# A change to a kernel

A Trainium2 kernel in Tile. Each change is traced through the code before it is run; then its result is given, and at the end why.

## The inputs

From the reference program:

~~~python
D_MODEL = 2048
BATCH = 1
SEQ = 256
DEPTH = 2
N_A_LAYERS = DEPTH // 2
N_B_LAYERS = DEPTH - N_A_LAYERS
CHUNK = 128
A_EXPAND = 2
A_WIDTH = A_EXPAND * D_MODEL
A_GROUPS = 8
A_GROUP_DIM = A_WIDTH // A_GROUPS
B_HEADS = 16
B_HEAD_DIM = D_MODEL // B_HEADS
B_WIDTH = B_HEADS * B_HEAD_DIM
Q_BLOCK = 128
DN_ALPHA = (2.0 * DEPTH) ** 0.25
DN_BETA = (8.0 * DEPTH) ** -0.25
LN_EPS = 1e-5
kernel_name = "yoco_gmlp_stickbreaking_deepnorm"
_drawn_inputs = setup_inputs
def setup_inputs(seed: int = 0) -> dict:
    key = jax.random.key(seed)
    ks = jax.random.split(key, 16)
    f32 = jnp.float32
    x = jax.random.normal(ks[0], (BATCH, SEQ, D_MODEL), f32)
    a_w_in = jax.random.normal(ks[1], (N_A_LAYERS, D_MODEL, 3 * A_WIDTH), f32) * D_MODEL ** -0.5
    a_b_in = 0.02 * jax.random.normal(ks[2], (N_A_LAYERS, 3 * A_WIDTH), f32)
    a_vln_g = 1.0 + 0.02 * jax.random.normal(ks[3], (N_A_LAYERS, A_WIDTH), f32)
    a_vln_b = 0.02 * jax.random.normal(ks[4], (N_A_LAYERS, A_WIDTH), f32)
    a_w_s = jax.random.normal(ks[5], (N_A_LAYERS, A_GROUPS, CHUNK, CHUNK), f32) * CHUNK ** -0.5
    a_b_s = 1.0 + 0.02 * jax.random.normal(ks[6], (N_A_LAYERS, A_GROUPS, CHUNK), f32)
    a_w_out = jax.random.normal(ks[7], (N_A_LAYERS, A_WIDTH, D_MODEL), f32) * (A_WIDTH ** -0.5 * DN_BETA)
    kv_w = jax.random.normal(ks[8], (D_MODEL, 2 * B_WIDTH), f32) * D_MODEL ** -0.5
    b_w_in = jax.random.normal(ks[9], (N_B_LAYERS, D_MODEL, 2 * B_WIDTH), f32) * D_MODEL ** -0.5
    b_w_out = jax.random.normal(ks[10], (N_B_LAYERS, B_WIDTH, D_MODEL), f32) * (B_WIDTH ** -0.5 * DN_BETA)
    ln_g = 1.0 + 0.02 * jax.random.normal(ks[11], (DEPTH, D_MODEL), f32)
    ln_b = 0.02 * jax.random.normal(ks[12], (DEPTH, D_MODEL), f32)
    return {"x": x, "a_w_in": a_w_in, "a_b_in": a_b_in, "a_vln_g": a_vln_g, "a_vln_b": a_vln_b,
            "a_w_s": a_w_s, "a_b_s": a_b_s, "a_w_out": a_w_out, "kv_w": kv_w,
            "b_w_in": b_w_in, "b_w_out": b_w_out, "ln_g": ln_g, "ln_b": ln_b}
def setup_inputs(seed=0):
    import zlib
    import numpy as np
    out = dict(_drawn_inputs(seed))
    spreads = {}
    factors = {'a_b_in': 8.0, 'a_vln_g': 8.0, 'a_vln_b': 8.0, 'a_b_s': 8.0}
    for name, (base, spread) in spreads.items():
        noise = np.random.default_rng([zlib.crc32(name.encode()), seed]).standard_normal(out[name].shape)
        drawn = base * np.exp(spread * noise) if base else spread * noise
        out[name] = __import__('jax').numpy.asarray(drawn.astype(out[name].dtype))
    for name, factor in factors.items():
        out[name] = (out[name] * factor).astype(out[name].dtype)
    return out
~~~

## The kernel

This version passes the check below.

~~~python
from contextlib import ExitStack
import concourse.bass as bass
import concourse.tile as tile
from concourse import mybir
from concourse.masks import make_identity
from concourse._compat import with_exitstack
F32 = mybir.dt.float32
F32R = mybir.dt.float32r
AF = mybir.ActivationFunctionType
ALU = mybir.AluOpType
PSUM = bass.MemoryType.PSUM
P = 128
D = 2048
S = 256
NTOK = S // P
AW = 4096
G = 8
NT = 512
KD = D // P
KA = AW // P
HEADS = 16
HPT = NT // P
ALPHA = 4.0 ** 0.25
EPS = 1e-5
SCALE = float(P) ** -0.5
CK = 2
WB = 5
TAIL = 7
WARM = 8
@with_exitstack
def trunk_kernel(ctx, tc, x, xT, w_in, b_in, vln_g, vln_b, w_sT, b_sT, w_out, kv_w, bw_in, bw_out, ln_g, ln_b, out):
    nc = tc.nc
    const = ctx.enter_context(tc.tile_pool(name="const", bufs=1))
    wraw = ctx.enter_context(tc.tile_pool(name="wraw", bufs=5))
    wspl = ctx.enter_context(tc.tile_pool(name="wspl", bufs=WB))
    big = ctx.enter_context(tc.tile_pool(name="big", bufs=20))
    bcp = ctx.enter_context(tc.tile_pool(name="bcp", bufs=3))
    small = ctx.enter_context(tc.tile_pool(name="small", bufs=4))
    ps_acc = ctx.enter_context(tc.tile_pool(name="ps_acc", bufs=4, space=PSUM))
    ps_aux = ctx.enter_context(tc.tile_pool(name="ps_aux", bufs=4, space=PSUM))
    uid = [0]
    def nm(s):
        uid[0] += 1
        return f"{s}_{uid[0]}"
    def big_tile(shape, dt, s):
        return big.tile(shape, dt, tag="big", name=nm(s))
    def aux(s):
        return ps_aux.tile([P, NT], F32, tag="aux", name=nm(s))
    def bcast(row, q=nc.gpsimd):
        t = bcp.tile([P, NT], F32, tag="bc", name=nm("bc"))
        q.dma_start(t, row.partition_broadcast(P))
        return t
    def split(hi, lo, src):
        nc.scalar.copy(hi, src)
        nc.vector.tensor_tensor(out=lo, in0=src, in1=hi.bitcast(F32), op=ALU.subtract)
    def mm3(acc, ah, al, bh, bl, start, stop, **kw):
        nc.tensor.matmul(acc, lhsT=ah, rhs=bh, start=start, stop=False, **kw)
        nc.tensor.matmul(acc, lhsT=ah, rhs=bl, start=False, stop=False, **kw)
        nc.tensor.matmul(acc, lhsT=al, rhs=bh, start=False, stop=stop, **kw)
    ident = const.tile([P, P], F32, name="ident")
    make_identity(nc, ident)
    zrow = big_tile([P, NT], F32, "zrow")
    nc.vector.memset(zrow, 0.0)
    eps_t = const.tile([P, 1], F32, name="eps_t")
    nc.vector.memset(eps_t, EPS)
    lut = small.tile([P, 1], F32, tag="lut", name="lut", bufs=1)
    nc.scalar.activation(lut, eps_t, AF.Gelu_apprx_tanh)
    wz = big_tile([P, NT], F32R, "wz")
    nc.vector.tensor_copy(wz, zrow)
    warm = aux("warm")
    for i in range(WARM):
        nc.tensor.matmul(warm, lhsT=wz[:, 0:P], rhs=wz, start=(i == 0), stop=(i == WARM - 1))
    xTh = const.tile([P, KD, S], F32R, name="xTh")
    xTl = const.tile([P, KD, S], F32R, name="xTl")
    def load_chunk(wv, c, col0, spill=False, ahead=None):
        r = wraw.tile([P, CK, NT], F32, tag="raw", name=nm("raw"))
        src = wv[:, c * CK : (c + 1) * CK, col0 : col0 + NT]
        if not ahead:
            nc.sync.dma_start(r, src)
        if spill:
            wh, wl = big_tile([P, CK, NT], F32R, "wh"), big_tile([P, CK, NT], F32R, "wl")
        else:
            wh = wspl.tile([P, CK, NT], F32R, tag="wh", name=nm("wh"))
            wl = wspl.tile([P, CK, NT], F32R, tag="wl", name=nm("wl"))
        if ahead:
            for j in range(CK):
                ahead(j - CK)
                nc.sync.dma_start(r[:, j, :], src[:, j, :])
                split(wh[:, j, :], wl[:, j, :], r[:, j, :])
        else:
            split(wh, wl, r)
        return wh, wl
    def gemm(w, col0, nk, stat, evac, tail=0, head=0, ahead=None, halves=False):
        accs = [ps_acc.tile([P, NT], F32, tag="acc", name=nm("acc")) for _ in range(NTOK)]
        wv = w.rearrange("(k p) n -> p k n", p=P)
        nch = nk // CK
        wh, wl = [None] * nch, [None] * nch
        def load(c):
            halve = halves and c == 0
            if ahead and not halve:
                ahead(c)
            wh[c], wl[c] = load_chunk(wv, c, col0, spill=nch - tail <= c < nch - WB, ahead=ahead if halve else None)
        def use(c, toks):
            for j in range(CK):
                k = c * CK + j
                sh, sl = stat(k)
                for tok in toks:
                    ts = slice(tok * P, (tok + 1) * P)
                    mm3(accs[tok], sh[:, ts], sl[:, ts], wh[c][:, j, :], wl[c][:, j, :],
                        start=(k == 0), stop=(k == nk - 1))
        both = list(range(NTOK))
        for c in range(head):
            load(c)
            use(c, [0])
        for c in range(head):
            use(c, [1])
        for c in range(head, nch - tail):
            load(c)
            use(c, both)
        for c in range(nch - tail, nch):
            load(c)
            use(c, [0])
        if tail:
            evac(0, accs[0])
            for c in range(nch - tail, nch):
                use(c, [1])
            evac(1, accs[1])
        else:
            for tok in both:
                evac(tok, accs[tok])
    def rsqrt_var(mv, s):
        ve = small.tile([P, 1], F32, tag="ve", name=nm("ve"))
        nc.vector.tensor_scalar(out=ve, in0=mv[:, 1:2], scalar1=EPS, scalar2=None, op0=ALU.add)
        sd = small.tile([P, 1], F32, tag="sd", name=nm("sd"))
        nc.scalar.activation(sd, ve, AF.Sqrt)
        y0 = small.tile([P, 1], F32, tag="y0", name=nm("y0"))
        nc.vector.reciprocal(y0, sd)
        t = small.tile([P, 1], F32, tag="nt", name=nm("nt"))
        nc.vector.tensor_scalar(out=t, in0=y0, scalar1=y0, scalar2=ve, op0=ALU.mult, op1=ALU.mult)
        t2 = small.tile([P, 1], F32, tag="nt2", name=nm("nt2"))
        nc.vector.tensor_scalar(out=t2, in0=t, scalar1=-0.5, scalar2=1.5, op0=ALU.mult, op1=ALU.add)
        y1 = small.tile([P, 1], F32, tag="y1", name=nm(s))
        nc.vector.tensor_tensor(out=y1, in0=y0, in1=t2, op=ALU.mult)
        return y1
    def aggregate(stats, s):
        mv = small.tile([P, 2], F32, tag="mv", name=nm("mv"))
        nc.vector.bn_aggr(mv, stats)
        return mv, rsqrt_var(mv, s)
    def ln_apply(dst, src, mv, rstd, g, b):
        nc.vector.scalar_tensor_tensor(out=dst, in0=src, scalar=mv[:, 0:1], in1=g, op0=ALU.subtract, op1=ALU.mult)
        nc.vector.scalar_tensor_tensor(out=dst, in0=dst, scalar=rstd, in1=b, op0=ALU.mult, op1=ALU.add)
    xTv = xT.rearrange("(k p) t -> p k t", p=P)
    def load_xT(a, b, q):
        xr = big_tile([P, b - a, S], F32, "xTr")
        q.dma_start(xr, xTv[:, a:b, :])
        for i in range(a, b, 2):
            e = min(i + 2, b)
            split(xTh[:, i:e, :], xTl[:, i:e, :], xr[:, i - a : e - a, :])
    def xstat(k):
        return xTh[:, k, :], xTl[:, k, :]
    def x_ahead(c):
        if c < 0:
            load_xT(c + CK, c + CK + 1, nc.scalar)
        else:
            load_xT(c * CK, (c + 1) * CK, nc.sync)
    vt = []
    vstats = const.tile([P, NTOK, G, 6], F32, name="vstats")
    for n in range(G):
        v = big_tile([P, NTOK, NT], F32, "v")
        vt.append(v)
        bias = []
        def ahead(c, n=n, bias=bias):
            if n == 0:
                x_ahead(c)
            if c == 5:
                bias.append(bcast(b_in[AW + n * NT : AW + (n + 1) * NT], nc.sync))
        def evac_v(tok, acc, v=v, bias=bias, n=n):
            nc.vector.tensor_tensor(out=v[:, tok, :], in0=acc, in1=bias[0], op=ALU.add)
            nc.scalar.activation(v[:, tok, :], v[:, tok, :], AF.Gelu_apprx_tanh)
            nc.vector.bn_stats(vstats[:, tok, n, :], v[:, tok, :])
        gemm(w_in, AW + n * NT, KD, xstat, evac_v, ahead=ahead, halves=n == 0)
    wsh = big_tile([P, G, P], F32R, "wsh")
    wsl = big_tile([P, G, P], F32R, "wsl")
    wsr = big_tile([P, G, P], F32, "wsr")
    nc.sync.dma_start(wsr, w_sT.rearrange("g s t -> s g t"))
    nc.gpsimd.affine_select(out=wsr, in_=wsr, pattern=[[0, G], [1, P]], base=0, channel_multiplier=-1,
                            compare_op=ALU.is_ge, fill=0.0)
    split(wsh, wsl, wsr)
    bs = const.tile([P, G], F32, name="bs")
    nc.sync.dma_start(bs, b_sT)
    vmv, vrs = [], []
    for tok in range(NTOK):
        m, r = aggregate(vstats[:, tok, :, :], f"vrs{tok}")
        m2 = const.tile([P, 2], F32, name=f"vmv{tok}")
        r2 = const.tile([P, 1], F32, name=f"vrstd{tok}")
        nc.vector.tensor_copy(m2, m)
        nc.vector.tensor_copy(r2, r)
        vmv.append(m2)
        vrs.append(r2)
    zTh, zTl = [], []
    for n in range(G):
        gam = bcast(vln_g[n * NT : (n + 1) * NT])
        bet = bcast(vln_b[n * NT : (n + 1) * NT])
        v = vt[n]
        vh = big_tile([P, NTOK, NT], F32R, "vh")
        vl = big_tile([P, NTOK, NT], F32R, "vl")
        for tok in range(NTOK):
            ln_apply(v[:, tok, :], v[:, tok, :], vmv[tok], vrs[tok], gam, bet)
            split(vh[:, tok, :], vl[:, tok, :], v[:, tok, :])
        u = big_tile([P, NTOK, NT], F32, "u")
        ubias = bcast(b_in[n * NT : (n + 1) * NT])
        def evac_u(tok, acc, u=u, bias=ubias, vh=vh, vl=vl, n=n):
            nc.vector.tensor_tensor(out=u[:, tok, :], in0=acc, in1=bias, op=ALU.add)
            nc.scalar.activation(u[:, tok, :], u[:, tok, :], AF.Gelu_apprx_tanh)
            mp = aux("mix")
            mm3(mp, wsh[:, n, :], wsl[:, n, :], vh[:, tok, :], vl[:, tok, :], True, True)
            nc.vector.scalar_tensor_tensor(out=u[:, tok, :], in0=mp, scalar=bs[:, n : n + 1], in1=u[:, tok, :],
                                           op0=ALU.add, op1=ALU.mult)
        gemm(w_in, n * NT, KD, xstat, evac_u)
        gt = big_tile([P, NTOK, NT], F32, "g")
        gbias = bcast(b_in[2 * AW + n * NT : 2 * AW + (n + 1) * NT])
        def evac_g(tok, acc, gt=gt, bias=gbias, u=u):
            nc.vector.tensor_tensor(out=gt[:, tok, :], in0=acc, in1=bias, op=ALU.add)
            nc.scalar.activation(gt[:, tok, :], gt[:, tok, :], AF.Silu)
            nc.vector.tensor_tensor(out=gt[:, tok, :], in0=gt[:, tok, :], in1=u[:, tok, :], op=ALU.mult)
        gemm(w_in, 2 * AW + n * NT, KD, xstat, evac_g)
        zh = big_tile([P, HPT, S], F32R, "zh")
        zl = big_tile([P, HPT, S], F32R, "zl")
        zTh.append(zh)
        zTl.append(zl)
        for half in range(2):
            tp = aux("ztp")
            for kk in range(2):
                for tok in range(NTOK):
                    c = (2 * half + kk) * P
                    nc.tensor.transpose(out=tp[:, (kk * NTOK + tok) * P : (kk * NTOK + tok + 1) * P],
                                        in_=gt[:, tok, c : c + P], identity=ident)
            hs = slice(2 * half, 2 * half + 2)
            split(zh[:, hs, :], zl[:, hs, :], tp.rearrange("p (k t) -> p k t", k=2))
    def residual_gemm(w, nk, stat, rt, layer, finish):
        stats = [small.tile([P, 4, 6], F32, tag=f"st{tok}", name=nm("st"), bufs=1) for tok in range(NTOK)]
        gb = []
        for n in range(4):
            last = n == 3
            def evac(tok, acc, n=n, last=last):
                r = rt[n][:, tok, :]
                with tc.high_priority():
                    nc.vector.scalar_tensor_tensor(out=r, in0=r, scalar=ALPHA, in1=acc, op0=ALU.mult, op1=ALU.add)
                    nc.vector.bn_stats(stats[tok][:, n, :], r)
                    if last:
                        mv, rstd = aggregate(stats[tok], "lrs")
                        finish(tok, mv, rstd, gb)
            if last:
                for m in range(4):
                    cs = slice(m * NT, (m + 1) * NT)
                    lt = big_tile([P, 2, NT], F32, "lgb")
                    g, b = lt[:, 0, :], lt[:, 1, :]
                    nc.gpsimd.dma_start(g, ln_g[layer, cs].partition_broadcast(P))
                    nc.gpsimd.dma_start(b, ln_b[layer, cs].partition_broadcast(P))
                    gb.append((g, b))
            gemm(w, n * NT, nk, stat, evac, tail=TAIL if last else 0)
    xv = x.rearrange("(c p) n -> p c n", p=P)
    rt = []
    for n in range(4):
        r = big_tile([P, NTOK, NT], F32, "r")
        nc.gpsimd.dma_start(r, xv[:, :, n * NT : (n + 1) * NT])
        rt.append(r)
    def finish1(tok, mv, rstd, gb):
        for m in range(4):
            g, b = gb[m]
            r = rt[m][:, tok, :]
            ln_apply(r, r, mv, rstd, g, b)
            tp = aux("xtp")
            for kk in range(4):
                nc.tensor.transpose(out=tp[:, kk * P : (kk + 1) * P], in_=r[:, kk * P : (kk + 1) * P], identity=ident)
            ks, ts = slice(4 * m, 4 * m + 4), slice(tok * P, (tok + 1) * P)
            split(xTh[:, ks, ts], xTl[:, ks, ts], tp.rearrange("p (k t) -> p k t", k=4))
    def zstat(k):
        return zTh[k // HPT][:, k % HPT, :], zTl[k // HPT][:, k % HPT, :]
    residual_gemm(w_out, KA, zstat, rt, 0, finish1)
    ntri = const.tile([P, P], F32R, name="ntri")
    nones = const.tile([P, P], F32R, name="nones")
    tri_f = small.tile([P, P], F32, tag="trif", name="tri_f", bufs=1)
    nc.vector.memset(tri_f, -1.0)
    nc.vector.tensor_copy(nones, tri_f)
    nc.gpsimd.affine_select(out=tri_f, in_=tri_f, pattern=[[-1, P]], base=0, channel_multiplier=1,
                            compare_op=ALU.is_ge, fill=0.0)
    nc.vector.tensor_copy(ntri, tri_f)
    att = ctx.enter_context(tc.tile_pool(name="att", bufs=1))
    SC = S + P
    zero = att.tile([P, P], F32, name="zero")
    nc.vector.memset(zero, 0.0)
    def padded(s):
        t = att.tile([P, NT], F32R, name=s)
        nc.vector.tensor_copy(t[:, 0:P], zero)
        return t
    sps = [(padded(f"sph{i}"), padded(f"spl{i}")) for i in range(2)]
    wts = [(padded(f"wth{i}"), padded(f"wtl{i}")) for i in range(HPT)]
    def scratch(s):
        return bcp.tile([P, NT], F32, tag="bc", name=nm(s))
    def diag(t):
        d = t[:, 0:S].rearrange("p (c w) -> p c w", w=P)
        nc.gpsimd.affine_select(out=d, in_=d, pattern=[[0, 2], [1, P]], base=-1, channel_multiplier=-1,
                                compare_op=ALU.is_ge, fill=0.0)
    kw = dict(skip_group_check=True)
    def gemm_T(w, col0, evac):
        accs = [ps_acc.tile([P, NT], F32, tag="acc", name=nm("acc")) for _ in range(2)]
        wv = w.rearrange("(k p) n -> p k n", p=P)
        for c in range(KD // CK):
            wh, wl = load_chunk(wv, c, col0)
            for i in range(HPT):
                o = accs[i // 2][:, (i % 2) * S : (i % 2 + 1) * S]
                for j in range(CK):
                    k = c * CK + j
                    cs = slice(i * P, (i + 1) * P)
                    mm3(o, wh[:, j, cs], wl[:, j, cs], xTh[:, k, :], xTl[:, k, :],
                        start=(k == 0 and i % 2 == 0), stop=(k == KD - 1), **kw)
        for i in range(2):
            evac(slice(2 * i, 2 * i + 2), accs[i].rearrange("p (h t) -> p h t", h=2))
    def scores(h, qT, kT):
        (qh, ql), (kh, kl) = qT, kT
        zp = aux("zp")
        mm3(zp[:, 0:S], kh[:, h, P:S], kl[:, h, P:S], qh[:, h, :], ql[:, h, :], True, False, **kw)
        mm3(zp[:, S : 2 * S], kh[:, h, 0:P], kl[:, h, 0:P], qh[:, h, :], ql[:, h, :], False, False, **kw)
        z = zp[:, P:NT]
        sp = scratch("sp")[:, 0:SC]
        nc.scalar.activation(sp, z, AF.Abs)
        nc.scalar.activation(sp, sp, AF.Exp, scale=-1.0)
        nc.scalar.activation(sp, sp, AF.Ln, bias=1.0)
        nc.vector.scalar_tensor_tensor(out=sp, in0=z, scalar=0.0, in1=sp, op0=ALU.max, op1=ALU.add)
        diag(sp)
        sph, spl = sps[h % 2]
        split(sph[:, P:NT], spl[:, P:NT], sp)
        for s_ in (sph, spl):
            nc.tensor.matmul(z, lhsT=ntri, rhs=s_[:, P:NT], start=False, stop=False, **kw)
        for s_ in (sph, spl):
            nc.tensor.matmul(zp[:, S : 2 * S], lhsT=nones, rhs=s_[:, 0:S], start=False, stop=s_ is spl, **kw)
        w = scratch("w")[:, 0:SC]
        nc.scalar.activation(w, z, AF.Exp)
        diag(w)
        wh, wl = wts[h]
        split(wh[:, P:NT], wl[:, P:NT], w)
    def weighted(i, v, sg, z2h, z2l):
        vh, vl = v
        op = aux("op")
        for hh in range(2):
            h = 2 * i + hh
            wh, wl = wts[h]
            hs = slice(h * P, (h + 1) * P)
            o = op[:, hh * S : (hh + 1) * S]
            mm3(o, vh[:, 0, hs], vl[:, 0, hs], wh[:, S:NT], wl[:, S:NT], hh == 0, False, **kw)
            mm3(o, vh[:, 1, hs], vl[:, 1, hs], wh[:, 0:S], wl[:, 0:S], False, hh == 1, **kw)
        z2 = scratch("z2").rearrange("p (h t) -> p h t", h=2)
        i2 = slice(2 * i, 2 * i + 2)
        nc.vector.tensor_tensor(out=z2, in0=op.rearrange("p (h t) -> p h t", h=2), in1=sg[:, i2, :], op=ALU.mult)
        split(z2h[:, i2, :], z2l[:, i2, :], z2)
    z2s = []
    for j in range(4):
        v = big_tile([P, NTOK, NT], F32R, "avh"), big_tile([P, NTOK, NT], F32R, "avl")
        gemm(kv_w, D + j * NT, KD, xstat, lambda tok, acc, v=v: split(v[0][:, tok, :], v[1][:, tok, :], acc),
             head=WB if j == 0 else 0)
        kT = big_tile([P, HPT, S], F32R, "kTh"), big_tile([P, HPT, S], F32R, "kTl")
        gemm_T(kv_w, j * NT, lambda i, acc, kT=kT: split(kT[0][:, i, :], kT[1][:, i, :], acc))
        qT = big_tile([P, HPT, S], F32R, "qTh"), big_tile([P, HPT, S], F32R, "qTl")
        def evac_q(i, acc, qT=qT):
            h, l = qT[0][:, i, :], qT[1][:, i, :]
            nc.scalar.mul(h, acc, SCALE)
            nc.vector.scalar_tensor_tensor(out=l, in0=acc, scalar=SCALE, in1=h.bitcast(F32), op0=ALU.mult, op1=ALU.subtract)
        gemm_T(bw_in, j * NT, evac_q)
        for h in range(HPT):
            scores(h, qT, kT)
        sg = big_tile([P, HPT, S], F32, "sg")
        gemm_T(bw_in, D + j * NT, lambda i, acc, sg=sg: nc.scalar.activation(sg[:, i, :], acc, AF.Silu))
        z2h, z2l = big_tile([P, HPT, S], F32R, "z2h"), big_tile([P, HPT, S], F32R, "z2l")
        z2s.append((z2h, z2l))
        for i in range(HPT // 2):
            weighted(i, v, sg, z2h, z2l)
    def z2stat(k):
        h, l = z2s[k // HPT]
        return h[:, k % HPT, :], l[:, k % HPT, :]
    ov = out.rearrange("(c p) n -> p c n", p=P)
    def finish2(tok, mv, rstd, gb):
        for m in range(4):
            g, b = gb[m]
            r = rt[m][:, tok, :]
            ln_apply(r, r, mv, rstd, g, b)
            nc.sync.dma_start(ov[:, tok, m * NT : (m + 1) * NT], r)
    residual_gemm(bw_out, KD, z2stat, rt, 1, finish2)
_INS = ["x", "xT", "w_in", "b_in", "vln_g", "vln_b", "w_sT", "b_sT", "w_out", "kv_w", "bw_in", "bw_out", "ln_g", "ln_b"]
def kernel(x, a_w_in, a_b_in, a_vln_g, a_vln_b, a_w_s, a_b_s, a_w_out, kv_w, b_w_in, b_w_out, ln_g, ln_b):
    import numpy as np
    import concourse.bacc as bacc
    from concourse.bass_utils import run_bass_kernel_spmd
    c = np.ascontiguousarray
    x = np.asarray(x)
    arrays = {
        "x": c(x[0]),
        "xT": c(x[0].T),
        "w_in": c(a_w_in[0]),
        "b_in": c(a_b_in[0]),
        "vln_g": c(a_vln_g[0]),
        "vln_b": c(a_vln_b[0]),
        "w_sT": c(np.asarray(a_w_s)[0].transpose(0, 2, 1)),
        "b_sT": c(np.asarray(a_b_s)[0].T),
        "w_out": c(a_w_out[0]),
        "kv_w": c(kv_w),
        "bw_in": c(b_w_in[0]),
        "bw_out": c(b_w_out[0]),
        "ln_g": c(ln_g),
        "ln_b": c(ln_b),
    }
    nc = bacc.Bacc("TRN2", target_bir_lowering=False, num_devices=1)
    args = [nc.dram_tensor(f"in_{n}", arrays[n].shape, mybir.dt.from_np(arrays[n].dtype), kind="ExternalInput").ap()
            for n in _INS]
    args.append(nc.dram_tensor("out_0", (S, D), F32, kind="ExternalOutput").ap())
    with tile.TileContext(nc, schedule_with_timeline_sim=True) as tc:
        trunk_kernel(tc, *args)
    r = run_bass_kernel_spmd(nc, [{f"in_{n}": arrays[n] for n in _INS}], core_ids=[0])
    return r.results[0]["out_0"].reshape(1, S, D)
~~~

## The check

Each version is built for the chip and then run in the instruction-level simulator with its race detector on. The run must end, and the outputs must be finite and agree with the reference within bounds. A version can fail by a data race, a semaphore race, a deadlock, NaN or inf, wrong values, a read of memory that it has not written, or a refusal by the build. The simulator fills memory that was never written with NaN and refuses most reads of bytes that still belong to an earlier tile. Tile gives a tile its slot at its first write; tiles of one tag take their slots in the order in which the code first writes them, while other ready work may be reordered; a deadlock over slots is found when the kernel is built.

## Change 1, to the kernel above

~~~diff
--- before.py
+++ after.py
@@ -25,15 +25,19 @@
 SCALE = float(P) ** -0.5
 CK = 2
 WB = 5
+HPINS = {6: (0, 1)}
 TAIL = 7
-WARM = 8
+HEAD = 7
+ACT_M = (1, 3)
+PINS = {4: (0, 1), 5: (2, 3)}
+WARM = 7
 @with_exitstack
-def trunk_kernel(ctx, tc, x, xT, w_in, b_in, vln_g, vln_b, w_sT, b_sT, w_out, kv_w, bw_in, bw_out, ln_g, ln_b, out):
+def trunk_kernel(ctx, tc, x, xT, w_in, b_in, vln_g, vln_b, w_sT, b_sT, w_out, kv_w, bw_in, bw_out, ln_g, ln_b, ln_gT, ln_bT, out):
     nc = tc.nc
     const = ctx.enter_context(tc.tile_pool(name="const", bufs=1))
     wraw = ctx.enter_context(tc.tile_pool(name="wraw", bufs=5))
     wspl = ctx.enter_context(tc.tile_pool(name="wspl", bufs=WB))
-    big = ctx.enter_context(tc.tile_pool(name="big", bufs=20))
+    big = ctx.enter_context(tc.tile_pool(name="big", bufs=26))
     bcp = ctx.enter_context(tc.tile_pool(name="bcp", bufs=3))
     small = ctx.enter_context(tc.tile_pool(name="small", bufs=4))
     ps_acc = ctx.enter_context(tc.tile_pool(name="ps_acc", bufs=4, space=PSUM))
@@ -54,9 +58,10 @@
         nc.scalar.copy(hi, src)
         nc.vector.tensor_tensor(out=lo, in0=src, in1=hi.bitcast(F32), op=ALU.subtract)
     def mm3(acc, ah, al, bh, bl, start, stop, **kw):
-        nc.tensor.matmul(acc, lhsT=ah, rhs=bh, start=start, stop=False, **kw)
+        first = nc.tensor.matmul(acc, lhsT=ah, rhs=bh, start=start, stop=False, **kw)
         nc.tensor.matmul(acc, lhsT=ah, rhs=bl, start=False, stop=False, **kw)
         nc.tensor.matmul(acc, lhsT=al, rhs=bh, start=False, stop=stop, **kw)
+        return first
     ident = const.tile([P, P], F32, name="ident")
     make_identity(nc, ident)
     zrow = big_tile([P, NT], F32, "zrow")
@@ -90,7 +95,7 @@
         else:
             split(wh, wl, r)
         return wh, wl
-    def gemm(w, col0, nk, stat, evac, tail=0, head=0, ahead=None, halves=False):
+    def gemm(w, col0, nk, stat, evac, tail=0, head=0, ahead=None, halves=False, cuts=1, after=None):
         accs = [ps_acc.tile([P, NT], F32, tag="acc", name=nm("acc")) for _ in range(NTOK)]
         wv = w.rearrange("(k p) n -> p k n", p=P)
         nch = nk // CK
@@ -99,19 +104,33 @@
             halve = halves and c == 0
             if ahead and not halve:
                 ahead(c)
-            wh[c], wl[c] = load_chunk(wv, c, col0, spill=nch - tail <= c < nch - WB, ahead=ahead if halve else None)
-        def use(c, toks):
+            wh[c], wl[c] = load_chunk(wv, c, col0, spill=nch - tail <= c < nch - WB or c < head - WB, ahead=ahead if halve else None)
+        full = [(slice(0, NT), accs[0])], [(slice(0, NT), accs[1])]
+        if cuts > 1:
+            w_ = NT // cuts
+            full = full[0], [(slice(i * w_, (i + 1) * w_), (aux("acc") if i else accs[1])[:, 0:w_]) for i in range(cuts)]
+        def use(c, toks, pieces=full):
+            first = None
             for j in range(CK):
                 k = c * CK + j
                 sh, sl = stat(k)
                 for tok in toks:
                     ts = slice(tok * P, (tok + 1) * P)
-                    mm3(accs[tok], sh[:, ts], sl[:, ts], wh[c][:, j, :], wl[c][:, j, :],
-                        start=(k == 0), stop=(k == nk - 1))
+                    for cs, acc in pieces[tok]:
+                        m = mm3(acc, sh[:, ts], sl[:, ts], wh[c][:, j, cs], wl[c][:, j, cs],
+                                start=(k == 0), stop=(k == nk - 1))
+                        first = first or m
+            return first
         both = list(range(NTOK))
         for c in range(head):
-            load(c)
-            use(c, [0])
+            if c < head - WB:
+                load(c)
+            else:
+                with tc.issue_after(after[0][0] if c < 9 else after[1][0]):
+                    load(c)
+            first = use(c, [0])
+            for m in HPINS.get(c, ()):
+                order(after[1][1][m], first)
         for c in range(head):
             use(c, [1])
         for c in range(head, nch - tail):
@@ -121,31 +140,41 @@
             load(c)
             use(c, [0])
         if tail:
-            evac(0, accs[0])
-            for c in range(nch - tail, nch):
-                use(c, [1])
-            evac(1, accs[1])
+            pins = evac(0, accs[0]) or {}
+            for cs, acc in full[1]:
+                for c in range(nch - tail, nch):
+                    first = use(c, [1], (None, [(cs, acc)]))
+                    for t in pins.get(c - (nch - tail), ()):
+                        order(t, first)
+                evac(1, acc, cs)
         else:
             for tok in both:
                 evac(tok, accs[tok])
-    def rsqrt_var(mv, s):
+    def order(*ins):
+        for a, b in zip(ins, ins[1:]):
+            tc.add_manual_dep(b.ins, a.ins.name,
+                              mybir.DependencyInfo(mybir.DependencyClass.NoSync, mybir.DependencyReason.DATA),
+                              reason="issue order")
+    def rsqrt_var(mv, s, fill=None):
         ve = small.tile([P, 1], F32, tag="ve", name=nm("ve"))
         nc.vector.tensor_scalar(out=ve, in0=mv[:, 1:2], scalar1=EPS, scalar2=None, op0=ALU.add)
         sd = small.tile([P, 1], F32, tag="sd", name=nm("sd"))
         nc.scalar.activation(sd, ve, AF.Sqrt)
         y0 = small.tile([P, 1], F32, tag="y0", name=nm("y0"))
-        nc.vector.reciprocal(y0, sd)
+        filler = fill() if fill else None
+        chain = [nc.vector.reciprocal(y0, sd)]
         t = small.tile([P, 1], F32, tag="nt", name=nm("nt"))
-        nc.vector.tensor_scalar(out=t, in0=y0, scalar1=y0, scalar2=ve, op0=ALU.mult, op1=ALU.mult)
+        chain.append(nc.vector.tensor_scalar(out=t, in0=y0, scalar1=y0, scalar2=ve, op0=ALU.mult, op1=ALU.mult))
         t2 = small.tile([P, 1], F32, tag="nt2", name=nm("nt2"))
-        nc.vector.tensor_scalar(out=t2, in0=t, scalar1=-0.5, scalar2=1.5, op0=ALU.mult, op1=ALU.add)
+        chain.append(nc.vector.tensor_scalar(out=t2, in0=t, scalar1=-0.5, scalar2=1.5, op0=ALU.mult, op1=ALU.add))
         y1 = small.tile([P, 1], F32, tag="y1", name=nm(s))
-        nc.vector.tensor_tensor(out=y1, in0=y0, in1=t2, op=ALU.mult)
-        return y1
-    def aggregate(stats, s):
+        chain.append(nc.vector.tensor_tensor(out=y1, in0=y0, in1=t2, op=ALU.mult))
+        order(*([filler] if filler else []), *chain)
+        return y1, chain[-1]
+    def aggregate(stats, s, fill=None):
         mv = small.tile([P, 2], F32, tag="mv", name=nm("mv"))
         nc.vector.bn_aggr(mv, stats)
-        return mv, rsqrt_var(mv, s)
+        return mv, *rsqrt_var(mv, s, fill and (lambda: fill(mv)))
     def ln_apply(dst, src, mv, rstd, g, b):
         nc.vector.scalar_tensor_tensor(out=dst, in0=src, scalar=mv[:, 0:1], in1=g, op0=ALU.subtract, op1=ALU.mult)
         nc.vector.scalar_tensor_tensor(out=dst, in0=dst, scalar=rstd, in1=b, op0=ALU.mult, op1=ALU.add)
@@ -190,7 +219,7 @@
     nc.sync.dma_start(bs, b_sT)
     vmv, vrs = [], []
     for tok in range(NTOK):
-        m, r = aggregate(vstats[:, tok, :, :], f"vrs{tok}")
+        m, r, _ = aggregate(vstats[:, tok, :, :], f"vrs{tok}")
         m2 = const.tile([P, 2], F32, name=f"vmv{tok}")
         r2 = const.tile([P, 1], F32, name=f"vrstd{tok}")
         nc.vector.tensor_copy(m2, m)
@@ -237,19 +266,24 @@
                                         in_=gt[:, tok, c : c + P], identity=ident)
             hs = slice(2 * half, 2 * half + 2)
             split(zh[:, hs, :], zl[:, hs, :], tp.rearrange("p (k t) -> p k t", k=2))
-    def residual_gemm(w, nk, stat, rt, layer, finish):
-        stats = [small.tile([P, 4, 6], F32, tag=f"st{tok}", name=nm("st"), bufs=1) for tok in range(NTOK)]
+    def residual_gemm(w, nk, stat, rt, layer, finish, fill=None, cuts=1):
+        groups = 3 + cuts
+        stats = [small.tile([P, groups, 6], F32, tag=f"st{tok}{cuts}", name=nm("st"), bufs=1) for tok in range(NTOK)]
         gb = []
         for n in range(4):
             last = n == 3
-            def evac(tok, acc, n=n, last=last):
-                r = rt[n][:, tok, :]
+            def evac(tok, acc, cs=slice(0, NT), n=n, last=last):
+                r = rt[n][:, tok, cs]
                 with tc.high_priority():
                     nc.vector.scalar_tensor_tensor(out=r, in0=r, scalar=ALPHA, in1=acc, op0=ALU.mult, op1=ALU.add)
-                    nc.vector.bn_stats(stats[tok][:, n, :], r)
-                    if last:
-                        mv, rstd = aggregate(stats[tok], "lrs")
-                        finish(tok, mv, rstd, gb)
+                    if last and cuts > 1 and tok == 0:
+                        for i in range(cuts):
+                            nc.vector.bn_stats(stats[tok][:, n + i, :], rt[n][:, tok, i * NT // cuts : (i + 1) * NT // cuts])
+                    else:
+                        nc.vector.bn_stats(stats[tok][:, n + cs.start * cuts // NT, :], r)
+                    if last and cs.stop == NT:
+                        mv, rstd, ins = aggregate(stats[tok], "lrs", fill and (lambda mv: fill(tok, mv, gb)))
+                        return finish(tok, mv, rstd, gb, ins)
             if last:
                 for m in range(4):
                     cs = slice(m * NT, (m + 1) * NT)
@@ -258,26 +292,52 @@
                     nc.gpsimd.dma_start(g, ln_g[layer, cs].partition_broadcast(P))
                     nc.gpsimd.dma_start(b, ln_b[layer, cs].partition_broadcast(P))
                     gb.append((g, b))
-            gemm(w, n * NT, nk, stat, evac, tail=TAIL if last else 0)
+            gemm(w, n * NT, nk, stat, evac, tail=TAIL if last else 0, cuts=cuts)
+        return gb
     xv = x.rearrange("(c p) n -> p c n", p=P)
     rt = []
     for n in range(4):
         r = big_tile([P, NTOK, NT], F32, "r")
         nc.gpsimd.dma_start(r, xv[:, :, n * NT : (n + 1) * NT])
         rt.append(r)
-    def finish1(tok, mv, rstd, gb):
+    gT = const.tile([P, KD], F32, name="gT")
+    bT = const.tile([P, KD], F32, name="bT")
+    nc.gpsimd.dma_start(gT, ln_gT)
+    nc.gpsimd.dma_start(bT, ln_bT)
+    anchor = []
+    def fill1(tok, mv, gb):
+        r = rt[0][:, tok, :]
+        return nc.vector.scalar_tensor_tensor(out=r, in0=r, scalar=mv[:, 0:1], in1=gb[0][0], op0=ALU.subtract, op1=ALU.mult)
+    def finish1(tok, mv, rstd, gb, ins):
+        last = []
+        anchor.append((ins.ins, last))
         for m in range(4):
+            r = rt[m][:, tok, :]
             g, b = gb[m]
-            r = rt[m][:, tok, :]
-            ln_apply(r, r, mv, rstd, g, b)
+            with tc.issue_after(ins.ins):
+                if m in ACT_M:
+                    nc.vector.tensor_scalar(out=r, in0=r, scalar1=mv[:, 0:1], scalar2=rstd, op0=ALU.subtract, op1=ALU.mult)
+                else:
+                    if m:
+                        nc.vector.scalar_tensor_tensor(out=r, in0=r, scalar=mv[:, 0:1], in1=g, op0=ALU.subtract, op1=ALU.mult)
+                    nc.vector.scalar_tensor_tensor(out=r, in0=r, scalar=rstd, in1=b, op0=ALU.mult, op1=ALU.add)
             tp = aux("xtp")
             for kk in range(4):
-                nc.tensor.transpose(out=tp[:, kk * P : (kk + 1) * P], in_=r[:, kk * P : (kk + 1) * P], identity=ident)
+                c = slice(kk * P, (kk + 1) * P)
+                t = nc.tensor.transpose(out=tp[:, c], in_=r[:, c], identity=ident)
+            last.append(t)
+            if m in ACT_M:
+                xf = bcp.tile([P, NT], F32, tag="bc", name=nm("xf"))
+                for kk in range(4):
+                    c, k = slice(kk * P, (kk + 1) * P), 4 * m + kk
+                    nc.scalar.activation(xf[:, c], tp[:, c], AF.Identity, scale=gT[:, k : k + 1], bias=bT[:, k : k + 1])
+                tp = xf
             ks, ts = slice(4 * m, 4 * m + 4), slice(tok * P, (tok + 1) * P)
             split(xTh[:, ks, ts], xTl[:, ks, ts], tp.rearrange("p (k t) -> p k t", k=4))
+        return {c: [last[m] for m in ms] for c, ms in PINS.items()}
     def zstat(k):
         return zTh[k // HPT][:, k % HPT, :], zTl[k // HPT][:, k % HPT, :]
-    residual_gemm(w_out, KA, zstat, rt, 0, finish1)
+    gb0 = residual_gemm(w_out, KA, zstat, rt, 0, finish1, fill=fill1)
     ntri = const.tile([P, P], F32R, name="ntri")
     nones = const.tile([P, P], F32R, name="nones")
     tri_f = small.tile([P, P], F32, tag="trif", name="tri_f", bufs=1)
@@ -288,14 +348,13 @@
     nc.vector.tensor_copy(ntri, tri_f)
     att = ctx.enter_context(tc.tile_pool(name="att", bufs=1))
     SC = S + P
-    zero = att.tile([P, P], F32, name="zero")
+    zero = att.tile([P, 2, P], F32, name="zero")
     nc.vector.memset(zero, 0.0)
     def padded(s):
-        t = att.tile([P, NT], F32R, name=s)
-        nc.vector.tensor_copy(t[:, 0:P], zero)
-        return t
-    sps = [(padded(f"sph{i}"), padded(f"spl{i}")) for i in range(2)]
-    wts = [(padded(f"wth{i}"), padded(f"wtl{i}")) for i in range(HPT)]
+        t = big_tile([P, 2, NT], F32R, s)
+        nc.vector.tensor_copy(t[:, :, 0:P], zero)
+        return t[:, 0, :], t[:, 1, :]
+    sps, wts = [], []
     def scratch(s):
         return bcp.tile([P, NT], F32, tag="bc", name=nm(s))
     def diag(t):
@@ -358,7 +417,10 @@
     for j in range(4):
         v = big_tile([P, NTOK, NT], F32R, "avh"), big_tile([P, NTOK, NT], F32R, "avl")
         gemm(kv_w, D + j * NT, KD, xstat, lambda tok, acc, v=v: split(v[0][:, tok, :], v[1][:, tok, :], acc),
-             head=WB if j == 0 else 0)
+             head=HEAD if j == 0 else 0, after=anchor)
+        if j == 0:
+            sps += [padded("sp_hl") for _ in range(2)]
+            wts += [padded("wt_hl") for _ in range(HPT)]
         kT = big_tile([P, HPT, S], F32R, "kTh"), big_tile([P, HPT, S], F32R, "kTl")
         gemm_T(kv_w, j * NT, lambda i, acc, kT=kT: split(kT[0][:, i, :], kT[1][:, i, :], acc))
         qT = big_tile([P, HPT, S], F32R, "qTh"), big_tile([P, HPT, S], F32R, "qTl")
@@ -367,6 +429,11 @@
             nc.scalar.mul(h, acc, SCALE)
             nc.vector.scalar_tensor_tensor(out=l, in0=acc, scalar=SCALE, in1=h.bitcast(F32), op0=ALU.mult, op1=ALU.subtract)
         gemm_T(bw_in, j * NT, evac_q)
+        if j == 0:
+            for m in ACT_M:
+                (g, b), r = gb0[m], rt[m]
+                for t, op in ((g, ALU.mult), (b, ALU.add)):
+                    nc.vector.tensor_tensor(out=r, in0=r, in1=t.unsqueeze(1).to_broadcast([P, NTOK, NT]), op=op)
         for h in range(HPT):
             scores(h, qT, kT)
         sg = big_tile([P, HPT, S], F32, "sg")
@@ -379,14 +446,20 @@
         h, l = z2s[k // HPT]
         return h[:, k % HPT, :], l[:, k % HPT, :]
     ov = out.rearrange("(c p) n -> p c n", p=P)
-    def finish2(tok, mv, rstd, gb):
-        for m in range(4):
-            g, b = gb[m]
-            r = rt[m][:, tok, :]
-            ln_apply(r, r, mv, rstd, g, b)
-            nc.sync.dma_start(ov[:, tok, m * NT : (m + 1) * NT], r)
-    residual_gemm(bw_out, KD, z2stat, rt, 1, finish2)
-_INS = ["x", "xT", "w_in", "b_in", "vln_g", "vln_b", "w_sT", "b_sT", "w_out", "kv_w", "bw_in", "bw_out", "ln_g", "ln_b"]
+    def fill2(tok, mv, gb):
+        r = rt[0][:, tok, :]
+        return nc.vector.scalar_tensor_tensor(out=r, in0=r, scalar=mv[:, 0:1], in1=gb[0][0], op0=ALU.subtract, op1=ALU.mult)
+    def finish2(tok, mv, rstd, gb, ins):
+        with tc.issue_after(ins.ins):
+            for m in range(4):
+                g, b = gb[m]
+                r = rt[m][:, tok, :]
+                if m:
+                    nc.vector.scalar_tensor_tensor(out=r, in0=r, scalar=mv[:, 0:1], in1=g, op0=ALU.subtract, op1=ALU.mult)
+                nc.vector.scalar_tensor_tensor(out=r, in0=r, scalar=rstd, in1=b, op0=ALU.mult, op1=ALU.add)
+                nc.sync.dma_start(ov[:, tok, m * NT : (m + 1) * NT], r)
+    residual_gemm(bw_out, KD, z2stat, rt, 1, finish2, fill=fill2, cuts=2)
+_INS = ["x", "xT", "w_in", "b_in", "vln_g", "vln_b", "w_sT", "b_sT", "w_out", "kv_w", "bw_in", "bw_out", "ln_g", "ln_b", "ln_gT", "ln_bT"]
 def kernel(x, a_w_in, a_b_in, a_vln_g, a_vln_b, a_w_s, a_b_s, a_w_out, kv_w, b_w_in, b_w_out, ln_g, ln_b):
     import numpy as np
     import concourse.bacc as bacc
@@ -408,6 +481,8 @@
         "bw_out": c(b_w_out[0]),
         "ln_g": c(ln_g),
         "ln_b": c(ln_b),
+        "ln_gT": c(np.asarray(ln_g)[0].reshape(KD, P).T),
+        "ln_bT": c(np.asarray(ln_b)[0].reshape(KD, P).T),
     }
     nc = bacc.Bacc("TRN2", target_bir_lowering=False, num_devices=1)
     args = [nc.dram_tensor(f"in_{n}", arrays[n].shape, mybir.dt.from_np(arrays[n].dtype), kind="ExternalInput").ap()
~~~

### Trace

1. The hunks, in order.
 - Constants: `HPINS`, `HEAD`, `ACT_M`, `PINS` are new, `WARM` becomes 7, and `big` goes from 20 to 26 slots.
 - `mm3` returns its first matmul.
 - `gemm` gains `cuts` and `after`, a wider spill test, a `full` list of (column slice, accumulator) pieces that may take an `aux` bank, and pins.
 - `order` is new. `rsqrt_var` and `aggregate` gain a filler and an instruction chain.
 - `residual_gemm` gains `fill` and `cuts`, stats tags `st{tok}{cuts}`, 3 + cuts groups, and returns `gb`.
 - `gT` and `bT` are new const tiles, each fed by a DMA.
 - `finish1` normalises m = 1, 3 before the transpose and applies gain and bias on ScalarE into `xf` (tag `bc`).
 - `padded` moves from `att` to `big`. `zero` becomes [P, 2, P].
 - At j = 0, `rt[1]` and `rt[3]` get gain and bias late.
 - `finish2` is reordered, and the last `residual_gemm` gets `cuts=2`. Two host arrays are added.

2. Does SBUF still fit? Per partition:
 - `big` 26 × 4096 = 106496, `wraw` 20480, `wspl` 2 × 5 × 4096 = 40960, `bcp` 3 × 2048 = 6144. Together 174080.
 - `const`: ident 512, eps 32, xTh and xTl 32768, vstats 384, bs 32, vmv and vrstd 128, ntri and nones 1024, gT and bT 128. Together 35008.
 - `small`: 7 tags × 4 × 32 = 896, lut 32, stats 96 + 96 + 128 + 128 = 448, trif 512. Together 1888.
 - `att`: 1024.

 The sum is 212000. The Trainium skill's SBUF page gives 224 KiB less 16 KiB of scratch, 212992 bytes. 992 bytes remain, and the growth over the old 211104 is only 896, because six 4 KiB slots replace twelve 2 KiB padded tiles. It fits unless hidden constants exceed 992 bytes; none are printed.

3. Can `big` run out and lock? At the last gemm of layer 0 there are 16 z tiles, 4 `r`, 4 `lgb` and 4 spill tiles (c = 9, 10), 28 against 26. Chunks 0..8 are used with both tokens, so z pairs 0..3 (k = 0..15) are released after c = 7, which frees 8. The later head spills (`c < head - WB`, so c = 0, 1) add 4 more: 20 + 4 = 24. In attention at j = 3 there are 4 `r`, 6 padded, 8 z2, and av 2, kT 2, qT 2, sg 1, which is 25. Each wait is met by a release that does not depend on the waiter.

4. Does the head of 7 fit `wspl`? Chunks 0 and 1 go to `big`, and chunks 2..6 fill the 5 slots of `wh` and `wl`. They are freed by `use(c, [1])`, and chunk 7 comes after. `issue_after(after[0][0] ...)` holds same-engine work behind the tok 0 `y1`, which depends only on layer 0. No cycle there.

5. Do the pins form a cycle? `HPINS` puts the tok 1 transposes m = 0, 1 before the chunk 6 tok 0 matmul. Those transposes need `rt` and `gb`, not that matmul. `PINS` puts the tok 0 transposes before pieces 4 and 5 of the tok 1 tail. Tok 0's normalisation needs `accs[0]`, complete before the tail's second pass. The four `xtp` tiles fit 4 aux banks and drain through ScalarE and VectorE. No cycle appears.

6. Is `finish1`'s arithmetic right? The filler does (r − mean)·g for m = 0, and the loop then skips that half through `if m:`. For m = 1, 3 the transpose puts feature k·128 + p on partition p, and `ln_g[0].reshape(KD, P).T` gives gT[p, k] that same feature. `Identity` reads PSUM and writes SBUF fp32 with [P, 1] pointers, which is legal. The late `rt[m]` update multiplies by g and then adds b, covering both tokens through the broadcast, before layer 1 reads `rt`. The values hold.

7. Are the moved padded tiles written before use? `padded` writes columns 0:128 of both halves, and `split(sph[:, P:NT], ...)` fills 128:512 before `s_[:, 0:S]` is read. `sps` and `wts` are filled at j = 0 before `scores`. That settles it.

8. Now the cut accumulators. For `cuts=2`, `w_ = 256`, and `full[1]` is `(0:256, accs[1][:, 0:256])` plus `(256:512, aux("acc")[:, 0:256])`. Only tok 1 is cut.

9. When n = 3 in layer 1, `tail=7`. The tail loop walks `for cs, acc in full[1]`: piece 0 goes over c = 1..7 and then `evac(1, accs[1][:, 0:256], 0:256)`, with stats row 3 + 0. Piece 1 is evacuated from the aux bank with row 3 + 256·2//512 = 4. `cs.stop == NT` triggers `aggregate` once. Tok 0 writes rows 3 and 4 from `rt`. All five stats rows are written, so this trip is sound.

10. And n = 0, 1, 2? The call is `gemm(w, n * NT, nk, stat, evac, tail=TAIL if last else 0, cuts=cuts)`. `tail` is conditional on `last`, but `cuts` is not. So cuts = 2 also with tail = 0.

11. Run n = 0 with nk = 16 and nch = 8. The loop `for c in range(head, nch - tail)` does `use(c, both)` with `pieces=full`. For c = 0, j = 0, tok 1, the first `mm3` writes `accs[1][:, 0:256]` and the second writes the aux bank's columns 0:256 from weight columns 256:512. The middle trip c = 4 and the last, c = 7, k = 15, go to the same two places. No matmul of this gemm names `accs[1][:, 256:512]`.

12. Who reads them? With tail 0 the path is `for tok in both: evac(tok, accs[tok])`. For tok 1, `cs` defaults to `slice(0, NT)`, and `scalar_tensor_tensor(out=r, in0=r, scalar=ALPHA, in1=acc, ...)` reads all 512 columns of `accs[1]`. Columns 256:512 were never written under this tile.

13. What lies there? `ps_acc` has 4 banks of tag `acc`, reused since layer 0; the preceding `gemm_T` accumulators filled whole banks. Those bytes therefore still belong to an earlier tile. A `first_mm` matmul clears bits over the bank, not data, by the Trainium skill's PSUM page, so nothing rewrites them. The right half of the product sits in an aux tile that nobody reads for n < 3.

14. Does anything save it? Layer 0 uses `cuts=1`, where `full[1]` is the whole `accs[1]`, so that call is sound. In layer 1 there is no branch in `gemm` that evacuates `full[1]` when `tail` is 0. The fault is met on every schedule, at n = 0 of the last projection.

15. Weighing: the space margin is thin but positive and no cycle was found, so the build should finish. The simulator should then reach layer 1's n = 0 evacuation of tok 1 and refuse the read of `accs[1][:, 256:512]`, which still holds an earlier tile's data. If that refusal did not come, stale finite sums would give wrong values. Forecast: a read of another tile's bytes.

Verdict before the run: it reads memory that it has not written, or goes out of bounds (chance of passing: 3 in 100).

### Result

The version read memory that it had not written, or went out of bounds.

~~~text
RuntimeError: Attempt to read data for psum tensor acc_1543_9660 (id: 155) accessed memory that's potentially conflicting with
  - acc_1470_9035 (line 366, id: 145)
~~~

## Trying a fix

Steps 10 to 13 found it: `cuts=cuts` reaches untailed gemms. Counting `nm` calls, `acc_1543_9660` (id 155) is layer 1's n = 0 `accs[1]`; `acc_1470_9035` (line 366, id 145) is the j = 3 query `gemm_T`'s. Cutting only when `last` restores whole accumulators elsewhere.

~~~diff
--- before.py
+++ after.py
@@ -293,5 +293,5 @@
                     nc.gpsimd.dma_start(b, ln_b[layer, cs].partition_broadcast(P))
                     gb.append((g, b))
-            gemm(w, n * NT, nk, stat, evac, tail=TAIL if last else 0, cuts=cuts)
+            gemm(w, n * NT, nk, stat, evac, tail=TAIL if last else 0, cuts=cuts if last else 1)
         return gb
     xv = x.rearrange("(c p) n -> p c n", p=P)
~~~

For n = 0, 1, 2 the matmuls again fill all 512 columns of both accumulators that `evac` reads. Only n = 3 is cut, and its tail evacuates both pieces and fills rows 3 and 4. SBUF space is unchanged and fewer aux banks are taken. The remaining risk is a value fault hidden so far, above all `bn_aggr` over groups of 512 and 256 elements, if it ignores their counts. Chance of passing: 87 in 100.

The patched version passed the check.

The run confirms that the cut calls for n < 3 were the fault and that nothing behind it fails the check: the n = 3 cut, its five stats rows and `bn_aggr` over 512 and 256 elements agree with the reference, though nothing was run on a chip. The patch cures the fault and keeps `cuts=2` where the tail evacuates both pieces. It gives up no part of the change's aim and adds no order.

## Why change 1 failed

An evacuation may read only columns that have been written under the current tile, here by its own matmuls; the stated check refuses bytes of an earlier tile. By the code a chip would be harmed too (not run): stale values enter `rt`, and the `aux` half is lost. In the passing kernel `gemm` had no `cuts`, so `mm3` filled the whole accumulator on both exit paths.

The trace in hindsight. The forecast was right. Step 10 decided it ("`tail` is conditional on `last`, but `cuts` is not"), and steps 11 to 13 carry it to the read. Recounted, 212000 bytes, growth 896, the 28 tiles, and stats row 4 all hold.

Step 5 is false in "pieces 4 and 5 of the tok 1 tail": layer 0 has one piece, and the pins are tail offsets 4 and 5, chunks 13 and 14. Its finding is unaffected.

The build ended, which settles the space margin of step 2 and the slot and pin cycles of steps 3 to 5 for this version. The numerical claims of step 6 were not settled by the failing run; the patched version keeps those lines and passed, so they hold within the check's bounds.

To carry over. When a helper gains an option that splits an accumulator into pieces, check every call that sets the option, and every exit path in the helper, for an evacuation that still reads the unsplit tile.
